# A change to a kernel

A Trainium2 kernel in raw Bass. Each change is traced through the code before it is run; then its result is given, and at the end why.

## The inputs

From the reference program:

~~~python
D_MODEL = 1024
BATCH = 1
SEQ = 1024
DEPTH = 2
DEC_BATCH = 8
DEC_SEQ = 8
PAST_LEN = 8192
PAGE_SIZE = 128
N_EVEN = (DEPTH + 1) // 2
N_ODD = DEPTH // 2
HG_HEADS = 4
HG_KDIM = 128
HG_VDIM = D_MODEL // 2 // HG_HEADS
HG_QDIM = HG_HEADS * HG_KDIM
HG_WIDTH = HG_HEADS * HG_VDIM
MLA_HEADS = 4
QK_NOPE = 128
QK_ROPE = 64
V_HEAD = 128
Q_LORA = 384
KV_LORA = 256
LAT_DIM = KV_LORA + QK_ROPE
MLA_WIDTH = MLA_HEADS * V_HEAD
MLA_SCALE = (QK_NOPE + QK_ROPE) ** -0.5
ROPE_THETA = 10000.0
Q_BLOCK = 128
NEG_BIG = -1e30
TINY = 1e-30
GLA_HEADS = 4
GLA_KEY = D_MODEL // 2
GLA_VAL = D_MODEL
GLA_HK = GLA_KEY // GLA_HEADS
GLA_HV = GLA_VAL // GLA_HEADS
GATE_RANK = 16
GATE_TAU = 16.0
D_FF = 4 * D_MODEL
CHUNK = 64
EPS = 1e-6
EVEN_SPLIT = [HG_QDIM, HG_QDIM, HG_WIDTH, HG_WIDTH, Q_LORA, KV_LORA, QK_ROPE]
EVEN_COLS = sum(EVEN_SPLIT)
ODD_SPLIT = [GLA_KEY, GLA_KEY, GLA_VAL, GLA_VAL, GATE_RANK]
ODD_COLS = sum(ODD_SPLIT)
kernel_name = 'hybrid_hgrn2_mla_gla_decode_step'
~~~

The reference program's inputs, by name, type and shape:

~~~text
x_prompt: float32 [1, 1024, 1024]
x_sample: float32 [8, 8, 1024]
cache_mla: float32 [1, 640, 128, 320]
state_hgrn: float32 [1, 8, 4, 128, 128]
state_gla: float32 [1, 8, 4, 128, 256]
page_table: int32 [8, 64]
norm_mix: float32 [2, 1024]
norm_mlp: float32 [2, 1024]
norm_final: float32 [1024]
w_in_even: float32 [1, 1024, 2752]
lower_bounds: float32 [1, 512]
hgrn_norm: float32 [1, 128]
q_norm: float32 [1, 384]
w_uq: float32 [1, 384, 768]
kv_norm: float32 [1, 256]
w_uk: float32 [1, 4, 256, 128]
w_uv: float32 [1, 4, 256, 128]
w_out_even: float32 [1, 1024, 1024]
w_in_odd: float32 [1, 1024, 3088]
w_alpha2: float32 [1, 16, 512]
b_alpha: float32 [1, 512]
gla_norm: float32 [1, 256]
w_out_odd: float32 [1, 1024, 1024]
w_up: float32 [2, 1024, 4096]
w_down: float32 [2, 4096, 1024]
~~~

## The kernel

This version passes the check below. Parts that the changes do not touch are left out, as marked.

~~~python
import math
from contextlib import ExitStack
import numpy as np
import concourse.bass as bass
from concourse import mybir
F32 = mybir.dt.float32
F32R = mybir.dt.float32r
I32 = mybir.dt.int32
ACT = mybir.ActivationFunctionType
ALU = mybir.AluOpType
AX = mybir.AxisListType
P = 128
# ... lines 13 to 15 left out
NB, TS = 8, 8
# ... lines 17 to 24 left out
Q_LORA, KV_LORA, ROPE = 384, 256, 64
LAT = KV_LORA + ROPE
PAGES = 64
# ... lines 28 to 40 left out
class Stage:
    def __init__(self, nc, name):
        self.nc, self.name, self.stack, self.sems = nc, name, ExitStack(), []
    def __enter__(self):
        return self
    def __exit__(self, *a):
        self.stack.__exit__(*a)
        self.nc.clear_and_free_semaphores(self.sems)
        self.nc.all_engine_barrier()
    def sb(self, name, shape, dt=F32):
        return self.stack.enter_context(self.nc.sbuf_tensor(f"{self.name}_{name}", shape, dt))
    def sb_twice(self, name, shape):
        rounded = self.sb(name, shape, F32R)
        size = 4 * math.prod(shape[1:])
        return rounded, self.nc.alloc_sbuf_tensor_at(f"{self.name}_{name}_plain", shape, F32, offset=self.nc.sbuf_base - size)
    def ps(self, name, shape, dt=F32):
        return self.stack.enter_context(self.nc.psum_tensor(f"{self.name}_{name}", shape, dt))
# ... lines 58 to 64 left out
    def block(self):
        return self.stack.enter_context(self.nc.Block())
# ... lines 67 to 72 left out
def keep_running(pe, K, bank, count):
    for _ in range(count):
        pe.matmul(bank[:, 0:P], K.ident[:], K.ident[:], start=True, stop=True)
# ... lines 76 to 78 left out
def load_stage(nc, K, following):
    TILES = 9
    def rows(tile):
        return P if tile < 8 else NS
    with Stage(nc, "load") as s:
        xin = s.sb("xin", [P, TILES, D])
        tp = [s.ps(f"tp{i}", [P, 4, P]) for i in range(4)]
        const_in, ident_in, xin_in = s.sem("const_in"), s.sem("ident_in"), [s.sem(f"xin_in{i}") for i in range(TILES)]
# ... lines 87 to 101 left out
        def _(pool):
            pool.memset(K.ones[:], 1.0)
# ... lines 104 to 109 left out
        def _(pe):
            pe.wait_ge(ident_in, 16)
            for tile in range(TILES):
                n, i = rows(tile), tile % 2
                pe.wait_ge(xin_in[tile], 16)
                for half in range(2):
                    if tile >= 2:
                        pe.wait_ge(copied_lo if half == 0 else copied_hi, tile - 1)
                    for k in range(4):
                        c = (4 * half + k) * P
                        last = pe.transpose(tp[2 * i + half][:, k, 0:n], xin[0:n, tile, c:c + P], K.ident[0:n, 0:n])
                    last.then_inc(turned, 1)
            pe.wait_ge(copied_hi, 8)
            keep_running(pe, K, tp[3][:, 0, :], 4)
        def copy_out(eng, copy, half, copied):
            for tile in range(TILES):
                n = rows(tile)
                eng.wait_ge(turned, 2 * tile + half + 1)
                copy(K.xT[:, 4 * half:4 * half + 4, tile * P:tile * P + n], tp[2 * (tile % 2) + half][:, :, 0:n]
                     ).then_inc(copied, 1)
        @block.scalar
        def _(act):
            act.dma_start(K.ident[:], K.c_ident).then_inc(ident_in, 16)
            for tile in range(1, TILES, 2):
                fetch(act, tile)
            copy_out(act, lambda o, x: act.activation(o, x, ACT.Copy), 0, copied_lo)
        @block.vector
        def _(dve):
            copy_out(dve, lambda o, x: dve.tensor_copy(o, x), 1, copied_hi)
def store_stage(nc, K):
    with Stage(nc, "store") as s:
        y, sq = s.sb("y", [P, 4, D]), s.sb("sq", [P, D])
        mean, root, rstd = s.sb("mean", [P, 9]), s.sb("root", [P, 9]), s.sb("rstd", [P, 9])
        weight = s.sb("weight", [P, D])
        tp = [s.ps(f"tp{i}", [P, D]) for i in range(4)]
        weight_in = s.sem("weight_in")
        turned, squared, rooted, inverted, normed = (s.sem(n) for n in ("turned", "squared", "rooted", "inverted", "normed"))
        y_out = [s.sem(f"y_out{i}") for i in range(4)]
        block = s.block()
        yp, ys = K.y_prompt, K.y_sample
        TILES = 9
        def rows(tile):
            return P if tile < 8 else NS
        @block.tensor
        def _(pe):
            for tile in range(TILES):
                if tile >= 4:
                    pe.wait_ge(normed, tile - 3)
                for k in range(KD):
                    last = pe.transpose(tp[tile % 4][0:rows(tile), k * P:(k + 1) * P],
                                        K.xT[:, k, tile * P:tile * P + rows(tile)], K.ident[:])
# ... lines 161 to 193 left out
class Norm:
    SUMS = [(0, 512), (512, 512), (1024, NS)]
    REST = KD - 1
    def __init__(self, s, K, sq, own=None):
        self.K, self.sq, self.own = K, sq, own
# ... lines 199 to 207 left out
    def pe(self, pe, parts):
# ... lines 209 to 212 left out
        for c in parts:
# ... lines 214 to 217 left out
            pe.matmul(out, self.K.ones[:], self.K.acc[:, t0:t0 + tn], start=True, stop=True).then_inc(self.mean_in, 1)
# ... lines 219 to 229 left out
        self.K, self.sq = K, sq
# ... lines 231 to 241 left out
def split_x(K, norm, x_hi, x_lo):
    def high(act, k, done):
        act.activation(x_hi[:, k, :], K.xT[:, k, :], ACT.Copy, scale=K.norms[:, norm, k:k + 1]).then_inc(done, 1)
# ... lines 245 to 248 left out
class FirstWeights:
# ... lines 250 to 254 left out
    def high(self, act, i):
        raw, hi, _ = self.half(i)
        act.activation(hi, raw, ACT.Copy).then_inc((self.half_hi, self.hi_done)[i], 1)
# ... lines 258 to 283 left out
    for step in range(KD + LAG):
# ... lines 285 to 303 left out
def mlp_stage(nc, K, name, norm, w_up, w_down, following):
# ... lines 305 to 321 left out
    with Stage(nc, name) as s:
# ... lines 323 to 341 left out
        copied, read, relued, squared, formed = (s.sem(n) for n in ("copied", "read", "relued", "squared", "formed"))
# ... lines 343 to 480 left out
        def _(act):
            def w_high(i):
# ... lines 483 to 498 left out
                act.activation(slot(i)[0], src, ACT.Copy).then_inc(whi_done, 1)
            def x_high(p):
                n = at[p]
                for kt in range(4):
                    if p in FIRST_FORMS:
                        odd, half = FIRST_FORMS[p]
                        k = 2 * kt + odd
                        act.activation(f_hi[:, n, kt, :], x_part(k, half), ACT.Copy, scale=w_norm(k)).then_inc(xhi_done, 1)
                    else:
# ... lines 508 to 511 left out
                        act.activation(f_hi[:, n, kt, :], src, ACT.Copy).then_inc(xhi_done, 1)
            def scale_b11():
                for kt in range(4):
                    act.activation(lo_plain[:, at[7], kt, :], x_part(2 * kt, 0), ACT.Copy, scale=w_norm(2 * kt)).then_inc(scaled, 1)
# ... lines 516 to 521 left out
            def copy(m, p):
                act.wait_ge(done, step_up[m, p] + 1)
                if p == 1:
# ... lines 525 to 527 left out
                    act.activation(two(b11), read_x(X[m % 2]), ACT.Copy).then_inc(copied, 1)
                elif p == 6:
                    if m:
                        act.wait_ge(out["b12"], 16 * m)
                    act.activation(two(b12), read_x(X[m % 2]), ACT.Copy).then_inc(copied, 1)
                else:
# ... lines 534 to 536 left out
                    act.activation(two(b22), read_x(Z), ACT.Copy).then_inc(copied, 1)
# ... lines 538 to 544 left out
            def a_high(b, n):
                act.wait_ge(a_in[b % 2][n], 16 * (b // 2 + 1))
                hi, _, plain = a_form(b, n)
                act.activation(hi, plain, ACT.Copy).then_inc(ahi_done, 1)
# ... lines 549 to 808 left out
        def _(pe):
# ... lines 810 to 814 left out
            def wait_low_form(p, kt):
                if p in (6, 7):
                    pe.wait_ge(xlo_pool, 4 * (6, 7).index(p) + kt + 1)
                else:
                    pe.wait_ge(xlo_dve, 4 * (1, 2, 5, 3, 4).index(p) + kt + 1)
# ... lines 820 to 844 left out
            def means():
                pe.wait_ge(last_added, 1)
                for c, (t0, tn) in enumerate(Norm.SUMS):
                    pe.matmul(mean_bank(c), K.ones[:], K.acc[:, t0:t0 + tn], start=True, stop=True).then_inc(mean_in, 1)
# ... lines 849 to 876 left out
            for v, p in DOWN:
# ... lines 878 to 886 left out
                if v % GROUPS == 0:
                    if b == 0:
                        pe.wait_ge(alo_dve, 2 * (n + 1))
                    elif n in ON_DVE:
                        pe.wait_ge(alo_dve, 2 * (N + len(ON_DVE) * (b - 1) + ON_DVE.index(n) + 1))
                    else:
                        pe.wait_ge(alo_pool, len(ON_POOL) * (b - 1) + ON_POOL.index(n) + 1)
# ... lines 894 to 896 left out
def even_stage(nc, K, M, following):
# ... lines 898 to 908 left out
    with Stage(nc, "even") as s:
# ... lines 910 to 926 left out
        M.z_stored = [16 * len(STORED[i::2]) for i in range(2)]
# ... lines 928 to 934 left out
        def store_index(g):
            return STORED.index(g)
# ... lines 937 to 973 left out
        def _(act):
            def split(g):
                i = g % 2
                act.activation(w_hi[:, i, :, :], raw[i], ACT.Copy).then_inc(hi_done, 1)
# ... lines 978 to 1090 left out
        def _(pe):
# ... lines 1092 to 1103 left out
            def mean(n, name):
# ... lines 1105 to 1107 left out
                for c, (t0, tn) in enumerate(Norm.SUMS):
# ... lines 1109 to 1111 left out
                    pe.matmul(norm.psum[c % 2][:, 0:tn], K.ones[:], sums[n][:, t0:t0 + tn], start=True, stop=True
# ... lines 1113 to 1121 left out
def latent_stage(nc, K, M):
# ... lines 1123 to 1142 left out
    with Stage(nc, "latent") as s:
# ... lines 1144 to 1182 left out
        def _(pe):
# ... lines 1184 to 1201 left out
            for h in range(HEADS):
                b = bank(("wt", h))
                for k in range(2):
                    last = pe.transpose(b[:, k * P:(k + 1) * P], M.wuk[:, 2 * h + k, :], K.ident[:])
                last.then_inc(filled, 1)
            for n in range(8):
                h, side = n // 2, n % 2
                b = bank(("kn", n))
                for k in range(2):
                    last = pe.matmul(b[:], M.wuk[:, 2 * h + k, :], M.ckv[:, k, side * 512:side * 512 + 512],
# ... lines 1212 to 1226 left out
            for n in range(9):
                b, rows = bank(("rows", n)), (P if n < 8 else NS)
                for k in range(2):
                    pe.transpose(b[0:rows, k * P:(k + 1) * P], M.ckv[:, k, n * P:n * P + rows], K.ident[:])
                pe.transpose(b[0:rows, KV_LORA:LAT], M.kpe[0:ROPE, n * P:n * P + rows], K.ident[0:ROPE, 0:ROPE]
# ... lines 1232 to 1239 left out
        def copies(eng, copy, name, done):
# ... lines 1241 to 1248 left out
            elif kind == "rows" and n < 8:
                last = copy(M.rows[:, n, :], b[:, 0:LAT])
            elif kind == "rows":
                last = copy(M.rows_new[:], b[0:NS, 0:LAT])
# ... lines 1253 to 1259 left out
        def _(act):
            def copy(o, x):
                return act.activation(o, x, ACT.Copy)
# ... lines 1263 to 1290 left out
        def _(dve):
            def turn(name):
                _, m, c = name
                t0, tn = CHUNKS[c]
                n = read_rot.index(name)
# ... lines 1296 to 1339 left out
def cached_rows(K):
    return K.cache.rearrange("g (u r) c -> (g u) (r c)", r=4)
def prompt_attention_stage(nc, K, M):
    TILES = [(h, qt) for h in range(HEADS) for qt in (range(8) if h % 2 == 0 else range(7, -1, -1))]
# ... lines 1344 to 1350 left out
    with Stage(nc, "pattn") as s:
# ... lines 1352 to 1365 left out
        pages, unit = s.sb("pages", [P, NB * PAGES], I32), s.sb("unit", [P, 1])
        table_in, index_made, starts_in, q_silu, clamped = (s.sem(n) for n in (
            "table_in", "index_made", "starts_in", "q_silu", "clamped"))
        page_in = [s.sem(f"page_in{i}") for i in range(M.AHEAD)]
        block = s.block()
        @block.sync
        def _(sp):
            sp.dma_start(pages[:], K.page_table.broadcast_to([P, NB * PAGES])).then_inc(table_in, 16)
            sp.dma_start(unit[:], K.c_unit).then_inc(table_in, 16)
            sp.dma_start(K.xT[:, 7, :], K.c_starts).then_inc(starts_in, 16)
            sp.dma_start(K.rows_prompt.rearrange("(i p) c -> p i c", p=P), M.rows[:]).then_inc(rows_out, 16)
            sp.dma_start(K.rows_sample, M.rows_new[:]).then_inc(rows_out, 16)
            for h in range(HEADS):
                sp.wait_ge(o_out, 8 * h + 8)
                sp.dma_start(K.mix[512 + h * P:512 + (h + 1) * P, 0:SEQ], o[:, h % 2, :]).then_inc(stored[h % 2], 16)
            sp.wait_ge(rows_out, 32)
        @block.gpsimd
        def _(pool):
            parts = M.index.shape[1] * P // pages.shape[1] // 8
            pool.wait_ge(table_in, 32)
            for n in range(parts):
                of = slice(32 * n, 32 * n + 32)
                pool.tensor_scalar(M.index[of, :], pages[of, n::parts], 32.0, unit[of, 0:1], ALU.mult, ALU.add
                                   ).then_inc(index_made, 1)
            pool.wait_ge(index_made, parts)
            for g in range(M.AHEAD):
                pool.indirect_dma_start(M.lat[:, g, :], None, cached_rows(K),
                                        bass.IndirectOffsetOnAxis(ap=M.index[:, g:g + 1], axis=0)).then_inc(page_in[g], 16)
            hq = K.xT[:, M.HQ, :]
            pool.tensor_tensor(hq, hq, K.xT[:, M.SIG, :], ALU.mult).then_inc(q_silu, 1)
            pool.wait_ge(q_silu, 1)
            pool.tensor_scalar(hq, hq, P ** -0.5, None, ALU.mult)
            for g in range(M.AHEAD):
                pool.wait_ge(page_in[g], 16)
        @block.vector
        def _(dve):
            def soften(n):
                (h, qt), x = TILES[n], n % 2
                dve.wait_ge(scored, n + 1)
                d = S[x][:, qt * P:(qt + 1) * P]
                dve.tensor_tensor(d, d, diag[:], ALU.add).then_inc(masked, 1)
                dve.wait_ge(masked, n + 1)
                dve.tensor_reduce(top[:, x:x + 1], S[x][:, 0:(qt + 1) * P], AX.X, ALU.max).then_inc(topped, 1)
                dve.wait_ge(topped, n + 1)
                dve.tensor_scalar(ntop[:, x:x + 1], top[:, x:x + 1], -SCALE, None, ALU.mult).then_inc(ntopped, 1)
            def divide(n):
                (h, qt), x = TILES[n], n % 2
                dve.wait_ge(expd, n + 1)
                dve.reciprocal(rden[:, x:x + 1], den[:, x:x + 1]).then_inc(inverted, 1)
# ... lines 1415 to 1439 left out
        def _(act):
# ... lines 1441 to 1447 left out
            def copy_lo(n):
# ... lines 1449 to 1453 left out
                act.activation(pT[:, x, 0:m, :], PT[:, 0:m, :], ACT.Copy).then_inc(out_lo, 1)
            def copy_o(n):
# ... lines 1456 to 1459 left out
                act.activation(o[:, h % 2, qt * P:(qt + 1) * P], O[x][:, 0:P], ACT.Copy).then_inc(o_out, 1)
            softmax(0)
            for i in range(2):
                for to, frm in ((ROPE, 0), (0, ROPE)):
                    act.activation(swapped[to:to + ROPE, i, :], M.qpe[frm:frm + ROPE, i, HALF:SEQ], ACT.Copy
# ... lines 1465 to 1473 left out
        def _(pe):
            def score(n):
# ... lines 1476 to 1485 left out
                for c, (k0, kn) in enumerate(chunks):
                    side = own if not wide(n) else c
                    of = slice(ROPE * side, ROPE * side + ROPE)
                    if side == own:
# ... lines 1490 to 1494 left out
            def turn(n):
# ... lines 1496 to 1501 left out
                for k in range(qt + 1):
                    last = pe.transpose(PT[:, k, :], p[:, x, k * P:(k + 1) * P], K.ident[:])
# ... lines 1504 to 1524 left out
def even_mix_stage(nc, K, M):
    Q = HEADS * TS
    GR, BL = 4, 4
    STEPS = NB * PAGES // (GR * BL)
    PER = STEPS // NB
    GROUPS = STEPS * GR
    RING = 12
# ... lines 1532 to 1535 left out
    ROWF = BL * LAT
# ... lines 1537 to 1559 left out
                    uses.extend((("m", h, c), "A") for c in range(NC))
                    uses.append((("S", h, 1), "D"))
        for step in range(STEPS):
            if step:
                uses.append((("p", step - 1), "A"))
            if step + 1 < STEPS:
                uses.extend((("k", step + 1, u), "D" if u in DVE_UNITS else "A") for u in range(UNITS))
            of_slot(2 * step + 1)
        uses.append((("p", STEPS - 1), "A"))
        return uses
    USES = banks_in_order()
    at = {name: n for n, (name, _) in enumerate(USES)}
    copies = {"A": 0, "D": 0}
    copied_at = {}
    for name, reader in USES:
        if name[0] not in "US":
            copies[reader] += 1
            copied_at[name] = copies[reader]
    def sigmoids_at(step):
# ... lines 1579 to 1584 stand in the diff
        fold, acc, m, den, pn, m_new, den_new = M.fold, M.acc, M.m, M.den, M.pn, M.m_new, M.den_new
        p, pT = s.sb("p", [P, 512]), s.sb("pT", [P, BL, P])
        gm, nm, alpha, gsum = (s.sb(n, [P, STEPS]) for n in ("gm", "nm", "alpha", "gsum"))
        nm_new = s.sb("nm_new", [Q, NB])
        newmask = p[0:Q, :].rearrange("q (b t) -> q b t", b=NB)
        sn = pT[0:Q, :, :].rearrange("q n t -> q (n t)").rearrange("q (b t) -> q b t", b=NB)
        hq, logf, hk, hb, soft, q_dec = (K.xT[:, i, :] for i in (M.HQ, M.LOGF, M.HK, M.HB, 4, 5))
        x = [K.xT[:, 6, :], K.xT[:, 7, :]]
        gate_sig, ho = x
        dec = s.sb("dec", [P, 2, T])
        sq, rstd = dec[:, 0, :], dec[:, 1, :]
        vg = s.sb("vg", [P, T])
        k_tok, v_tok = s.sb("k_tok", [P, C + 1, P]), s.sb("v_tok", [P, C + 1, P])
        a = s.sb("a", [P, C + 1, P])
        state, s0 = s.sb("state", [P, C, P]), s.sb("s0", [P, NB, P])
        v_own = s.sb("v_own", [NS, NB, P])
        levels, starts, own = s.sb("levels", [P, L, P], I32), s.sb("starts", [P, T]), s.sb("own", [NS, NB])
        last_dec = s.sb("last_dec", [P, C + NB])
        w_norm, lb = s.sb("w_norm", [P, 1]), M.lb
# ... lines 1604 to 1608 left out
        lat_in = [s.sem(f"lat_in{i}") for i in range(RING)]
# ... lines 1610 to 1620 left out
            "k_sig", "q_sig", "f_sig", "gate_sigged", "f_mixed", "f_clamped", "k_ready"))
        q_silu, q_ready, logged, clamped, b_made, k_diff, expb_out, k_decay = (s.sem(n) for n in (
            "q_silu", "q_ready", "logged", "clamped", "b_made", "k_diff", "expb_out", "k_decay"))
        q_dec_made, k_dec_made, diffed, decayed, x_made, paired, a_out = (s.sem(n) for n in (
            "q_dec_made", "k_dec_made", "diffed", "decayed", "x_made", "paired", "a_out"))
        s_made, h_valued, h_o_out, rstd_out, own_made, us_out = (s.sem(n) for n in (
            "s_made", "h_valued", "h_o_out", "rstd_out", "own_made", "us_out"))
        gate_made, normed, final, last_made = (s.sem(n) for n in ("gate_made", "normed", "final", "last_made"))
        s.take_over(M.o_stored)
        block = s.block()
        def row(base, h):
            return slice(base + h * P, base + (h + 1) * P)
        def half(ap, m, second):
            n = ap.shape[-1]
            return ap.rearrange("p (n m) -> p n m", m=2 * m)[:, :, m:2 * m] if second else \
                ap.rearrange("p (n m) -> p n m", m=2 * m)[:, :, 0:m]
        def width(n):
            return T if n + 1 < LS else SEQ
        def ring_slot(i):
# ... lines 1640 to 1645 stand in the diff
            return turned, at[name] + 1
        def emptied(name):
            kind, h, n = name if len(name) == 3 else (*name, 0)
            if kind == "U":
                return s_made, C * h + UC * n + UC
            if kind == "S":
                return us_out, 2 * h + n + 1
            return (read_dve if kind == "k" and n in DVE_UNITS else read_act), copied_at[name]
        @block.sync
        def _(sp):
            sp.dma_start(newmask, K.c_newmask).then_inc(mask_in, 16)
            sp.dma_start(starts[:], K.c_starts).then_inc(h_const, 16)
            sp.dma_start(levels[:], K.c_levels).then_inc(h_const, 16)
            sp.dma_start(own[:], K.c_own).then_inc(h_const, 16)
            sp.dma_start(vg[:], K.z[row(Z_I, 0), :]).then_inc(v_in, 16)
            for i in range(2):
                sp.wait_ge(M.o_stored[i], 16 * HEADS // 2)
            sp.dma_start(s0[:], K.state_hgrn[0][:, 0, :, :].rearrange("b k v -> k b v")).then_inc(s0_in, 16)
            def store_s0(h):
# ... lines 1665 to 1690 left out
            sp.wait_ge(x_made, 7 * HEADS)
            sp.wait_ge(paired, L * HEADS)
            sp.wait_ge(*filled(("d", HEADS - 1, 2)))
            sp.wait_ge(diffed, 7 * HEADS)
            sp.wait_ge(ho_stored, 16 * (HEADS - 1))
            for h in range(HEADS - 1):
                sp.dma_start(K.xT[:, h, :], K.mix[row(0, h), :]).then_inc(row_back, 16)
            for h, free in enumerate((None, None, (h_valued, 2 * HEADS), (gate_made, HEADS))):
                if free is not None:
                    sp.wait_ge(*free)
                sp.dma_start(K.xT[:, 3 + h, 0:SEQ], K.mix[row(4 * P, h), 0:SEQ]).then_inc(row_back, 16)
            store_s0(HEADS - 1)
            sp.wait_ge(state_stored, 16 * HEADS)
            sp.wait_ge(s0_stored, 16 * HEADS)
            sp.wait_ge(row_back, 16 * (2 * HEADS - 1))
        @block.gpsimd
        def _(pool):
            with nc.allow_non_contiguous_dma(reason="norm weights, once"):
                pool.dma_start(w_norm[:], K.hgrn_norm[0].rearrange("(c p) -> p c", p=P)).then_inc(h_norm, 16)
            def fetch(step):
                for j in range(GR):
                    g = step * GR + j
                    pool.indirect_dma_start(ring_slot(g % RING), None, cached_rows(K),
                                            bass.IndirectOffsetOnAxis(ap=index[:, g:g + 1], axis=0)).then_inc(lat_in[g % RING], 16)
            def prepare_q(h):
                pool.wait_ge(q_sig, h)
                pool.tensor_tensor(hq, hq, soft, ALU.mult).then_inc(q_silu, 1)
                pool.wait_ge(q_silu, h)
                pool.tensor_scalar(hq, hq, P ** -0.5, None, ALU.mult).then_inc(q_ready, 1)
            def difference(h, n):
                if n == 0:
                    if h:
                        pool.wait_ge(b_made, h)
                        pool.wait_ge(*filled(("m", h - 1, NC - 1)))
                if n == 1 and h:
                    pool.wait_ge(normed, h)
                if n >= 2:
                    pool.wait_ge(x_made, 7 * h + n - 1)
                w, d = width(n), LEVELS[n]
                blocks = hb[:, 0:w].rearrange("p (n m) -> p n m", m=2 * d)
                pool.tensor_tensor(dec[:, n % 2, 0:w].rearrange("p (n m) -> p n m", m=2 * d), blocks,
                                   blocks[:, :, d - 1:d].broadcast_to([P, w // (2 * d), 2 * d]),
                                   ALU.subtract).then_inc(diffed, 1)
            def own_values(h):
                pool.wait_ge(*emptied(("v", h, 2)))
# ... lines 1736 to 1762 left out
                slot(2 * step)
                if step and step + 2 < STEPS:
                    pool.wait_ge(valued, step)
                    fetch(step + 2)
                slot(2 * step + 1)
        @block.tensor
        def _(pe):
            def bank(name):
                if at[name] >= KT:
                    pe.wait_ge(*emptied(USES[at[name] - KT][0]))
                return bank_of(name)
            def turn_keys(step, u):
                b = bank(("k", step, u))
                side, part_of = u // 5, u % 5
                if part_of == 0:
                    for j in (2 * side, 2 * side + 1):
                        g = step * GR + j
                        if g >= M.AHEAD:
# ... lines 1781 to 1787 stand in the diff
                pe.wait_ge(*emptied(("k", step, ACT_UNITS[-1])))
                pe.wait_ge(*emptied(("k", step, DVE_UNITS[-1])))
                if step:
                    pe.wait_ge(expd, step)
                for f, part_of in enumerate(FORMS):
                    odd = f // 3
                    for j in range(GR):
                        end = pe.matmul(S[j * Q:(j + 1) * Q, odd * 256:(odd + 1) * 256], q[:, f, b, :],
                                        keys[:, 5 * (j // 2) + part_of, (j % 2) * 256:(j % 2) * 256 + 256],
                                        start=(f == 0), stop=(f == len(FORMS) - 1))
                end.then_inc(scored, 1)
            def turn_p(step):
                b = bank(("p", step))
                pe.wait_ge(expd, step + 1)
                for n in range(BL):
                    end = pe.transpose(b[:, n * P:(n + 1) * P], p[:, n * P:(n + 1) * P], K.ident[:])
                end.then_inc(turned, 1)
            def value(step):
# ... lines 1806 to 1813 left out
                for r in range(BL):
                    for j in range(GR):
                        end = pe.matmul(O[j * Q:(j + 1) * Q, 0:KV_LORA], pT[:, place[r], j * Q:(j + 1) * Q],
                                        latents(step, j)[:, r * LAT:r * LAT + KV_LORA], start=(r == 0), stop=(r == BL - 1))
                end.then_inc(valued, 1)
            def turn_tokens(h, kind, src):
                for g in range(3):
                    b = bank((kind, h, g))
                    for i in range(4 if g < 2 else 1):
                        t0 = (4 * g + i) * P
                        tn = min(P, T - t0)
                        end = pe.transpose(b[0:tn, i * P:(i + 1) * P], src[:, t0:t0 + tn], K.ident[:])
# ... lines 1826 to 1871 left out
            def head_end(h):
# ... lines 1873 to 1879 left out
                for c, (t0, tn) in enumerate(CHUNKS):
                    b = bank(("m", h, c))
                    pe.matmul(b[:, 0:tn], K.ones[:], sq[:, t0:t0 + tn], start=True, stop=True).then_inc(turned, 1)
# ... lines 1883 to 1932 left out
        def _(act):
            def copy_keys(step, u):
# ... lines 1935 to 1937 left out
                act.activation(keys[:, u, :], bank_of(("k", step, u))[:], ACT.Copy).then_inc(read_act, 1)
# ... lines 1939 to 1948 left out
            def copy_p(step):
# ... lines 1950 to 1954 left out
                act.activation(pT[:].rearrange("p n q -> p (n q)"), bank_of(("p", step))[:], ACT.Copy).then_inc(read_act, 1)
# ... lines 1956 to 1989 left out
            def copy_tokens(h, kind, tok):
                for g in range(3):
                    act.wait_ge(*filled((kind, h, g)))
                    b = bank_of((kind, h, g))
                    if g < 2:
                        act.activation(tok[:, 4 * g:4 * g + 4, :].rearrange("p c k -> p (c k)"), b[:], ACT.Copy
                                       ).then_inc(read_act, 1)
                    else:
                        act.activation(tok[0:NS, C, :], b[0:NS, 0:P], ACT.Copy).then_inc(read_act, 1)
# ... lines 1999 to 2007 left out
            def head_out(h):
                act.wait_ge(a_out, L * h + L)
                act.wait_ge(h_valued, 2 * h + 1)
                act.activation(ho[:, 0:SEQ], HB[:].rearrange("p c t -> p (c t)"), ACT.Copy)
                act.activation(sq[:, 0:SEQ], HB[:].rearrange("p c t -> p (c t)"), ACT.Square)
                act.wait_ge(h_valued, 2 * h + 2)
                act.activation(ho[:, SEQ:T], o_sample, ACT.Copy)
# ... lines 2015 to 2048 left out
            def shift(form, to, chunk, frm):
                act.activation(q[to:to + ROPE, form, :, :],
                               M.qs[frm:frm + ROPE, chunk, :, :, :].rearrange("p b h t -> p b (h t)"), ACT.Copy).then_inc(q_made, 1)
# ... lines 2052 to 2090 left out
        def _(dve):
# ... lines 2092 to 2096 left out
            def maxima(step):
                col, before = slice(step, step + 1), slice(step - 1, step)
                dve.wait_ge(scored, step + 1)
                out = m if step % PER == 0 else gm
                dve.tensor_reduce(out[:, col], S[:], AX.X, ALU.max).then_inc(gm_made, 1)
                dve.wait_ge(gm_made, step + 1)
                if step % PER == 0:
                    dve.tensor_scalar(nm[:, col], m[:, col], -SCALE, None, ALU.mult).then_inc(topped, 1)
                else:
                    dve.tensor_tensor(m[:, col], m[:, before], gm[:, col], ALU.max)
                    dve.tensor_scalar(nm[:, col], gm[:, col], m[:, before], -SCALE, ALU.max, ALU.mult).then_inc(topped, 1)
            def gather(step):
                col, before = slice(step, step + 1), slice(step - 1, step)
# ... lines 2110 to 2116 left out
                dve.scalar_tensor_tensor(out=den[:, col], in0=den[:, before], scalar=alpha[:, col], in1=gsum[:, col],
                                         op0=ALU.mult, op1=ALU.add)
                dve.scalar_tensor_tensor(out=acc[:, b, :], in0=acc[:, b, :], scalar=alpha[:, col], in1=O[:, 0:KV_LORA],
# ... lines 2120 to 2170 left out
            def keep(h, li):
                dve.wait_ge(paired, L * h + li + 1)
                if li == 0:
                    if h:
                        dve.wait_ge(h_valued, 2 * h)
                    for g in range(2):
                        dve.copy_predicated(a[:, 4 * g:4 * g + 4, :], levels[:, 0:1, :].broadcast_to([P, 4, P]),
                                            HB[:, 4 * g:4 * g + 4, :])
                    dve.copy_predicated(a[0:NS, C, 0:NS], levels[0:NS, 0, 0:NS], pair[0]).then_inc(a_out, 1)
                    return
                d = LEVELS[li - 1]
                n = P // (2 * d)
                dve.wait_ge(a_out, L * h + li)
                end = dve.copy_predicated(
                    a[:, 0:C, :].rearrange("p c (n m) -> p c n m", m=2 * d)[:, :, :, d:2 * d],
                    half(levels[:, li, :], d, True).unsqueeze(1).broadcast_to([P, C, n, d]),
                    HB[:].rearrange("p c (n m) -> p c n m", m=2 * d)[:, :, :, d:2 * d])
                if li < LS:
                    end = dve.copy_predicated(half(a[0:NS, C, 0:NS], d, True), half(levels[0:NS, li, 0:NS], d, True),
                                              half(pair[li % 2], d, True))
                end.then_inc(a_out, 1)
# ... lines 2192 to 2228 left out
            def slot(n, last_keys=None):
                for h in range(HEADS):
# ... lines 2231 to 2241 left out
                    if own_slot == (4 if h else 7):
                        keep(h, 0)
                    if 8 <= own_slot <= 14:
                        keep(h, own_slot - 7)
# ... lines 2246 to 2264 left out
            dve.tensor_tensor(fold[:], K.ident[:, 0:Q], K.ident[:, Q:2 * Q], ALU.add).then_inc(fold_made, 1)
            for n in (2, 3):
                dve.wait_ge(fold_made, n - 1)
                dve.tensor_tensor(fold[:], fold[:], K.ident[:, n * Q:(n + 1) * Q], ALU.add).then_inc(fold_made, 1)
# ... lines 2269 to 2299 left out
def odd_stage(nc, K, G, following):
# ... lines 2301 to 2333 left out
    with Stage(nc, "odd") as s:
# ... lines 2335 to 2422 left out
        def _(act):
            def split(g):
                i, w = g % 2, cols(g)
                act.activation(w_hi[:, i, :, 0:w], raw[i][:, :, 0:w], ACT.Copy).then_inc(hi_done, 1)
# ... lines 2427 to 2607 left out
def gla_stage(nc, K, G):
# ... lines 2609 to 2653 left out
    with Stage(nc, "gla") as s:
# ... lines 2655 to 2802 left out
        def _(pe):
# ... lines 2804 to 2823 left out
            def turn_keys(h):
                pe.wait_ge(k_in, 16 * h + 16)
                for g in range(3):
                    b = bank(("k", h, g))
                    for n in range(4 if g < 2 else 1):
                        t0 = (4 * g + n) * P
                        tn = min(P, T - t0)
                        end = pe.transpose(b[0:tn, n * P:(n + 1) * P], k_dec[:, t0:t0 + tn], K.ident[:])
                    end.then_inc(filled, 1)
            def turn_values(h):
                pe.wait_ge(v_in, 16 * h + 16)
                for g in range(5):
                    b = bank(("v", h, g))
                    for n in range(4 if g < 4 else 2):
# ... lines 2838 to 2840 left out
                        end = pe.transpose(b[0:tn, n * P:(n + 1) * P], v[:, vc, t0:t0 + tn], K.ident[:])
# ... lines 2842 to 2851 left out
            def values(h, part):
                vc, side = part // 2, part % 2
# ... lines 2854 to 2856 left out
                for n in range(4):
                    c = 4 * side + n
# ... lines 2859 to 2884 left out
            def means(h):
                pe.wait_ge(o_summed, h + 1)
                for c, (t0, tn) in enumerate(CHUNKS):
                    pe.matmul(bank(("m", h, c))[:, 0:tn], K.ones[:], early_sq[:, 0, t0:t0 + tn], start=True, stop=True
# ... lines 2889 to 2909 left out
        def _(act):
            def value_out(h, part):
                vc, side = part // 2, part % 2
                b, t = bank_of(("o", h, part)), slice(side * 512, side * 512 + 512)
# ... lines 2914 to 2918 left out
                act.activation(o_of(h)[:, vc, t], b[:], ACT.Copy).then_inc(o_read, 1)
                act.activation(sq_of(h)[:, vc, t], b[:], ACT.Square).then_inc(read_act, 1)
            def sample_out(h):
# ... lines 2922 to 2925 left out
                act.activation(o_of(h)[:, :, SEQ:T], b, ACT.Copy)
# ... lines 2927 to 2929 left out
            def copy_keys(h):
                for g in range(3):
# ... lines 2932 to 2935 left out
                    if g < 2:
                        act.activation(k_tok[:, 4 * g:4 * g + 4, :].rearrange("p c k -> p (c k)"), b[:], ACT.Copy
                                       ).then_inc(read_act, 1)
                    else:
                        act.activation(k_tok[0:NS, C, :], b[0:NS, 0:P], ACT.Copy).then_inc(read_act, 1)
            def copy_values(h):
# ... lines 2942 to 2944 left out
                for g in range(5):
                    wait_filled(act, ("v", h, g))
                    b = bank_of(("v", h, g))
                    if g < 4:
                        act.activation(v_tok[:, 2 * g:2 * g + 2, :].rearrange("p c k -> p (c k)"), b[:], ACT.Copy
                                       ).then_inc(read_act, 1)
                    else:
                        act.activation(v_tok[0:NS, C, :], b[0:NS, 0:V], ACT.Copy).then_inc(read_act, 1)
# ... lines 2953 to 2979 left out
        def _(dve):
            def keep(h, li):
                dve.wait_ge(paired, L * h + li + 1)
                a_h = a[:, h % 2, :, :]
                if li == 0:
                    if h >= 2:
                        wait_filled(dve, ("os", h - 2, 0))
                    else:
                        dve.wait_ge(cleared, h + 1)
                    for g in range(2):
                        dve.copy_predicated(a_h[:, 4 * g:4 * g + 4, :], levels[:, 0:1, :].broadcast_to([P, 4, P]),
                                            HB[:, 4 * g:4 * g + 4, :])
                    dve.copy_predicated(a_h[0:NS, C, 0:NS], levels[0:NS, 0, 0:NS], pair[0]).then_inc(a_out, 1)
                    return
                d = LEVELS[li - 1]
                n = P // (2 * d)
                dve.wait_ge(a_out, L * h + li)
                end = dve.copy_predicated(
                    a_h[:, 0:C, :].rearrange("p c (n m) -> p c n m", m=2 * d)[:, :, :, d:2 * d],
                    half(levels[:, li, :], d, True).unsqueeze(1).broadcast_to([P, C, n, d]),
                    HB[:].rearrange("p c (n m) -> p c n m", m=2 * d)[:, :, :, d:2 * d])
                if li < LS:
                    end = dve.copy_predicated(half(a_h[0:NS, C, 0:NS], d, True), half(levels[0:NS, li, 0:NS], d, True),
                                              half(pair[li % 2], d, True))
                end.then_inc(a_out, 1)
# ... lines 3005 to 3052 left out
            for p in range(HEADS + 1):
                for i in range(SLOTS):
                    if p < HEADS:
                        keep(p, i)
# ... lines 3057 to 3065 left out
def even_out_stage(nc, K, M, following):
    N, GR = KD, 4
# ... lines 3068 to 3070 left out
    def count(g, c):
        return ORDER.index((g, c)) + 1 if g < 2 else 3 * g + c + 1
    with Stage(nc, "evenout") as s:
# ... lines 3074 to 3127 left out
        def _(act):
            def high(k):
                act.activation(x_hi[:, k, columns(k)], K.xT[:, SLOT[k], columns(k)], ACT.Copy).then_inc(xhi_done, 1)
            def split(g):
# ... lines 3132 to 3134 left out
                act.activation(w_hi[:, g % 2, :, :], raw[g % 2], ACT.Copy).then_inc(hi_done, 1)
# ... lines 3136 to 3145 left out
            for b in range(NB):
                end = act.activation(M.pn[:, b, :], M.pn[:, b, :], ACT.Copy, scale=share_new[:, b:b + 1])
            end.then_inc(pn_shared, 1)
            act.wait_ge(joined, 1)
            act.activation(ot[:, 0, :], A[:, 0:KV_LORA], ACT.Copy).then_inc(joined_out, 1)
            high(4)
            act.wait_ge(ot_made, 1)
            act.activation(outT[:, 0, :, :].rearrange("p h (b t) -> p b h t", b=NB),
                           A[:, 0:NB * Q].rearrange("p (b h t) -> p b h t", b=NB, h=HEADS), ACT.Copy).then_inc(ot_out, 1)
# ... lines 3155 to 3157 left out
            act.activation(x_hi[:, HEADS:KD, SEQ:T], o, ACT.Copy).then_inc(xhi_done, 1)
# ... lines 3159 to 3164 left out
        def _(dve):
# ... lines 3166 to 3175 left out
            dve.tensor_tensor(part[:].rearrange("b (j q) -> b j q", q=Q), maxima,
                              top[:].unsqueeze(1).broadcast_to([NB, GR + 1, Q]), ALU.subtract).then_inc(merged, 1)
# ... lines 3178 to 3186 left out
            dve.tensor_tensor(weight[:].rearrange("b (j q) -> b j q", q=Q), weight[:].rearrange("b (j q) -> b j q", q=Q),
                              total[:, 1:2, :].broadcast_to([NB, GR + 1, Q]), ALU.mult).then_inc(weighed, 1)
# ... lines 3189 to 3219 left out
        def _(pe):
# ... lines 3221 to 3237 left out
            pe.transpose(A[0:NB, 0:P], M.m[:, ends], K.ident[:])
            pe.transpose(A[0:NB, P:P + Q], M.m_new[:], K.ident[0:Q, 0:Q])
            pe.transpose(A[0:NB, 256:256 + P], M.den[:, ends], K.ident[:])
            pe.transpose(A[0:NB, 256 + P:256 + P + Q], M.den_new[:], K.ident[0:Q, 0:Q]).then_inc(last_turned, 1)
# ... lines 3242 to 3245 left out
            pe.transpose(A[:, 0:NB], weight[:, 0:P], K.ident[0:NB, 0:NB])
            pe.transpose(A[0:Q, 256:256 + NB], weight[:, P:P + Q], K.ident[0:NB, 0:NB]).then_inc(back_turned, 1)
            early(0, 1)
            pe.wait_ge(pn_shared, 1)
            for b in range(NB):
                end = pe.transpose(B[0:NS, b * Q:(b + 1) * Q], M.pn[:, b, :], K.ident[0:Q, 0:Q])
# ... lines 3252 to 3256 left out
            for r, to in enumerate((A, B)):
                for j in range(GR):
                    pe.matmul(to[j * Q:(j + 1) * Q, 0:KV_LORA], sel[:, GR * r + j, :], M.acc[:, GR * r + j, :], start=True, stop=False)
                for j in range(GR):
                    end = pe.matmul(to[j * Q:(j + 1) * Q, 0:KV_LORA], pnT[:, GR * r + j, :], M.rows_new[0:NS, 0:KV_LORA],
# ... lines 3262 to 3267 left out
            for c, to in enumerate((A, B)):
                for r in range(2):
                    end = pe.transpose(to[:, r * P:(r + 1) * P], ot[:, r, c * P:(c + 1) * P], K.ident[:])
# ... lines 3271 to 3295 left out
def odd_out_stage(nc, K, G, following):
    N, VC, LAST = KD, 2, 6
    V = VC * P
    with Stage(nc, "oddout") as s:
# ... lines 3300 to 3343 left out
        def _(act):
            def high(k):
                if k >= LAST:
                    act.wait_ge(final, k - LAST + 1)
                act.activation(x_hi[:, k, :], K.xT[:, k, :], ACT.Copy).then_inc(xhi_done, 1)
            def split(g):
# ... lines 3350 to 3352 left out
                act.activation(w_hi[:, g % 2, :, :], raw[g % 2], ACT.Copy).then_inc(hi_done, 1)
# ... lines 3354 to 3411 left out
        def _(pe):
            def means(parts):
                pe.wait_ge(o_summed, 1)
                for c in parts:
# ... lines 3416 to 3418 left out
                    pe.matmul(mean[c % 2][:, 0:tn], K.ones[:], G.last_sq[:, 0, t0:t0 + tn], start=True, stop=True
# ... lines 3420 to 3440 left out
                    means((0, 1))
            for g in range(2, N):
                pe.wait_ge(lo_done, g + 1)
                for c, (t0, tn) in enumerate(CHUNKS):
                    pe.wait_ge(evacuated, 3 * (g - 2) + c + 1)
                    for k in range(KD):
                        last = mm3(pe, bank[g % 2][c][:, 0:tn], w_hi[:, g % 2, k, :], w_lo[:, g % 2, k, :],
                                   x_hi[:, k, t0:t0 + tn], x_lo[:, k, t0:t0 + tn], k == 0, k == KD - 1)
                    last.then_inc(summed, 1)
            pe.wait_ge(logged, NC)
            keep_running(pe, K, mean[0], 4)
def first_mixers(nc, K, between, following):
    with ExitStack() as stack:
        M = Kit()
        def keep(on, name, shape, dt=F32):
            return on.enter_context(nc.sbuf_tensor(f"mla_{name}", shape, dt))
        M.wuv, M.rows_new = keep(stack, "wuv", [P, 2, HEADS, P]), keep(stack, "rows_new", [NS, LAT])
        M.ckv_new, M.kpe_new = keep(stack, "ckv_new", [P, 2, NS]), keep(stack, "kpe_new", [P, NS])
        M.qs = keep(stack, "qs", [P, 3, NB, HEADS, TS])
# ... lines 3460 to 3466 stand in the diff
            M.cos, M.sin, M.rot = (keep(prompt, n, [P, w]) for n, w in (("cos", T), ("sin", T), ("rot", P)))
            even_stage(nc, K, M, between)
            M.ckv, M.kpe = K.xT[:, 3:5, :], K.xT[:, 5, :]
            M.rows, M.qn, M.qpe = (keep(prompt, n, w) for n, w in (
                ("rows", [P, 8, LAT]), ("qn", [P, HEADS, T]), ("qpe", [P, 2, T])))
            M.kn, M.v = keep(prompt, "kn", [P, HEADS, SEQ]), keep(prompt, "v", [P, 8, HEADS * P])
            latent_stage(nc, K, M)
            prompt_attention_stage(nc, K, M)
        Q, M.PER = HEADS * TS, PAGES // 16
        M.fold, M.acc = keep(stack, "fold", [P, Q]), keep(stack, "acc", [P, NB, KV_LORA])
        M.m, M.den = keep(stack, "m", [P, NB * M.PER]), keep(stack, "den", [P, NB * M.PER])
        M.pn, M.m_new, M.den_new = keep(stack, "pn", [Q, NB, NS]), keep(stack, "m_new", [Q, NB]), keep(stack, "den_new", [Q, NB])
        even_mix_stage(nc, K, M)
        even_out_stage(nc, K, M, following)
def second_mixer(nc, K, between, following):
    with ExitStack() as stack:
        G = Kit()
        def keep(name, shape, dt=F32):
            return stack.enter_context(nc.sbuf_tensor(f"gla_{name}", shape, dt))
        G.FB = 8
        G.f, G.starts = keep("f", [P, G.FB, T]), keep("starts", [P, T])
        G.last_dec, G.own = keep("last_dec", [P, HEADS, SEQ // P + NB]), keep("own", [NS, NB])
        L = len(LEVELS) + 1
        G.levels = G.starts[:, 0:L * P].bitcast(I32).rearrange("p (l t) -> p l t", l=L)
        G.w_norm, G.rstd = keep("w_norm", [P, 2]), keep("rstd", [P, T])
        G.last_gate, G.last_sq, G.last_o = (G.f[:, i:i + 2, :] for i in (0, 2, 4))
        odd_stage(nc, K, G, between)
        gla_stage(nc, K, G)
        odd_out_stage(nc, K, G, following)
def program(nc, K):
    with ExitStack() as stack:
# ... lines 3498 to 3504 stand in the diff
            return w[:, 0:P].rearrange("(k p) n -> p k n", p=P)
        even_in, even_out, odd_out = K.w_in_even[0], K.w_out_even[0], K.w_out_odd[0]
        odd_in = K.w_in_odd[0][:, G_R:G_R + P]
        load_stage(nc, K, columns(even_in))
        first_mixers(nc, K, columns(even_out), columns(K.w_up[0]))
        mlp_stage(nc, K, "mlp0", 1, K.w_up[0], K.w_down[0], columns(odd_in))
        second_mixer(nc, K, columns(odd_out), columns(K.w_up[1]))
        mlp_stage(nc, K, "mlp1", 3, K.w_up[1], K.w_down[1], None)
        store_stage(nc, K)
def constants():
    f = np.float32
    pos = np.concatenate([np.arange(SEQ)] + [PAGES * P + np.arange(TS)] * NB)
    inv = (ROPE_THETA ** (-np.arange(ROPE // 2) / (ROPE // 2))).astype(f)
    ang = (pos.astype(f)[None, :] * inv[:, None]).astype(np.float64)
    cos = np.tile(np.cos(ang), (4, 1)).astype(f)
    sin = np.tile(np.concatenate([-np.sin(ang), np.sin(ang)]), (2, 1)).astype(f)
    rot = np.zeros((P, P), f)
    rot[np.arange(P) ^ (ROPE // 2), np.arange(P)] = 1
    i = np.arange(P)
# ... lines 3524 to 3529 left out
    starts = np.ones((P, T), f)
    starts[:, 0:SEQ:P] = 0
    starts[:, SEQ::TS] = 0
    return dict(c_ident=np.eye(P, dtype=f), c_cos=cos, c_sin=sin, c_rot=rot, c_causal=causal,
                c_newmask=np.where(seen, 0, NEG).astype(f), c_levels=np.stack(pairs, 1).astype(np.int32),
                c_starts=starts, c_own=(tok[:, None] // TS == np.arange(NB)[None, :]).astype(f),
                c_unit=(i % 32).astype(f)[:, None])
OUTPUTS = dict(y_prompt=(1, SEQ, D), y_sample=(NB, TS, D), mla_rows_prompt=(1, 1, SEQ, LAT),
               mla_rows_sample=(1, NB, TS, LAT), hgrn_state_prompt=(1, 1, HEADS, P, P),
# ... lines 3539 to 3541 left out
    K = Kit()
    K.x_prompt, K.x_sample = a["x_prompt"][0], a["x_sample"].rearrange("b t d -> (b t) d")
    K.cache, K.page_table = a["cache_mla"][0], a["page_table"].rearrange("(a b) p -> a (b p)", a=1)
    K.state_hgrn, K.state_gla = a["state_hgrn"], a["state_gla"]
    K.norm_mix, K.norm_mlp, K.norm_final = a["norm_mix"], a["norm_mlp"], a["norm_final"]
    K.w_in_even, K.w_out_even, K.w_in_odd, K.w_out_odd = a["w_in_even"], a["w_out_even"], a["w_in_odd"], a["w_out_odd"]
    K.w_up, K.w_down, K.w_uq, K.w_uk, K.w_uv = a["w_up"], a["w_down"], a["w_uq"], a["w_uk"], a["w_uv"]
    K.q_norm, K.kv_norm, K.hgrn_norm, K.gla_norm = a["q_norm"], a["kv_norm"], a["hgrn_norm"], a["gla_norm"]
    K.lower_bounds, K.w_alpha2, K.b_alpha = a["lower_bounds"], a["w_alpha2"], a["b_alpha"]
    K.c_ident, K.c_cos, K.c_sin, K.c_rot, K.c_causal = a["c_ident"], a["c_cos"], a["c_sin"], a["c_rot"], a["c_causal"]
    K.c_newmask, K.c_levels, K.c_starts, K.c_own = a["c_newmask"], a["c_levels"], a["c_starts"], a["c_own"]
    K.c_unit = a["c_unit"]
    K.z = nc.dram_tensor("projections", [Z_ROWS, T], F32, kind="Internal").ap()
    K.mix = nc.dram_tensor("mixed", [D, T], F32, kind="Internal").ap()
    K.forms = nc.dram_tensor("forms", [HEADS, len(LEVELS) + 2, P, T], F32, kind="Internal").ap()
    K.hidden = nc.dram_tensor("hidden", [len(PRODUCTS), FF // (2 * P), P, T // 2], F32, kind="Internal").ap()
    K.x_save = nc.dram_tensor("residual", [P, KD, T], F32, kind="Internal").ap()
    K.y_prompt, K.y_sample = o["y_prompt"][0], o["y_sample"].rearrange("b t d -> (b t) d")
    K.rows_prompt = o["mla_rows_prompt"][0, 0]
    K.rows_sample = o["mla_rows_sample"][0].rearrange("b t c -> (b t) c")
    K.hgrn_prompt, K.hgrn_sample = o["hgrn_state_prompt"][0, 0], o["hgrn_state_sample"][0]
    K.gla_prompt, K.gla_sample = o["gla_state_prompt"][0, 0], o["gla_state_sample"][0]
# ... lines 3564 to 3575 left out
~~~

## The check

Each version is built for the chip and then run in the instruction-level simulator with its race detector on. The run must end, and the outputs must be finite and agree with the reference within bounds. A version can fail by a data race, a semaphore race, a deadlock, NaN or inf, wrong values, a read of memory that it has not written, or a refusal by the build. The simulator fills memory that was never written with NaN and refuses most reads of bytes that still belong to an earlier tile.

## Change 1, to the kernel above

~~~diff
--- before.py
+++ after.py
@@ -1579,6 +1579,7 @@
         return any(2 * step + LEAD - SLOTS * h == 14 for h in range(HEADS))
     with Stage(nc, "mix") as s:
         lat = s.sb("lat", [P, RING - M.AHEAD, ROWF])
+        lat_r = nc.alloc_sbuf_tensor_at("mix_lat_r", [P, RING - M.AHEAD, ROWF], F32R, offset=nc.sbuf_base - 4 * (RING - M.AHEAD) * ROWF)
         keys = s.sb("keys", [P, UNITS, 512])
         index = M.index
         q = s.sb("q", [P, 6, NB, Q])
@@ -1640,6 +1641,9 @@
             return M.lat[:, i, :] if i < M.AHEAD else lat[:, i - M.AHEAD, :]
         def latents(step, j):
             return ring_slot((step * GR + j) % RING)
+        def latents_r(step, j):
+            i = (step * GR + j) % RING
+            return M.lat_r[:, i, :] if i < M.AHEAD else lat_r[:, i - M.AHEAD, :]
         def bank_of(name):
             return KB[at[name] % KT]
         def filled(name):
@@ -1781,7 +1785,7 @@
                             pe.wait_ge(lat_in[g % RING], 16 * (g // RING + (g % RING >= M.AHEAD)))
                 for i in range(4):
                     col = (i % 2) * 2 * LAT + part_of * P
-                    end = pe.transpose(b[:, i * P:(i + 1) * P], latents(step, 2 * side + i // 2)[:, col:col + P], K.ident[:])
+                    end = pe.transpose(b[:, i * P:(i + 1) * P].bitcast(F32R), latents_r(step, 2 * side + i // 2)[:, col:col + P], K.ident_r[:])
                 end.then_inc(turned, 1)
             def score(step):
                 b = step // PER
@@ -3460,7 +3464,9 @@
         M.AHEAD = 4
         M.HQ, M.LOGF, M.HK, M.HB, M.SIG = 0, 1, 2, 3, 6
         M.lb = keep(stack, "lb", [P, 5, HEADS])
-        M.lat, M.index = keep(stack, "lat", [P, M.AHEAD, 4 * LAT]), keep(stack, "index", [P, NB * PAGES // 4], I32)
+        M.lat = keep(stack, "lat", [P, M.AHEAD, 4 * LAT])
+        M.lat_r = nc.alloc_sbuf_tensor_at("mla_lat_r", [P, M.AHEAD, 4 * LAT], F32R, offset=nc.sbuf_base - 4 * M.AHEAD * 4 * LAT)
+        M.index = keep(stack, "index", [P, NB * PAGES // 4], I32)
         with ExitStack() as prompt:
             M.diag = keep(prompt, "diag", [P, P])
             M.w_uq, M.wuk = keep(prompt, "w_uq", [P, 3, HEADS, 192]), keep(prompt, "wuk", [P, 2 * HEADS, P])
@@ -3498,7 +3504,9 @@
         def keep(name, shape, dt=F32):
             return stack.enter_context(nc.sbuf_tensor(name, shape, dt))
         K.xT = keep("xT", [P, KD, T])
-        K.ident, K.ones = keep("ident", [P, P]), keep("ones", [P, P])
+        K.ident = keep("ident", [P, P])
+        K.ident_r = nc.alloc_sbuf_tensor_at("ident_r", [P, P], F32R, offset=nc.sbuf_base - 4 * P)
+        K.ones = keep("ones", [P, P])
         K.norms, K.eps = keep("norms", [P, 4, KD]), keep("eps", [P, 1])
         K.first, K.acc = keep("first", [P, KD * P]), keep("acc", [P, T])
         def columns(w):
~~~

### Trace

1. The diff, hunk by hunk.
- Hunk 1: allocates `lat_r`, float32r, shape [128, 8, 1280], at `nc.sbuf_base - 4 * (RING - M.AHEAD) * ROWF`, directly after `lat`.
- Hunk 2: adds `latents_r(step, j)`, which picks `M.lat_r` for ring slots 0 to 3 and `lat_r` for slots 4 to 11.
- Hunk 3: the four transposes of `turn_keys` in `even_mix_stage` write `b[...]` bitcast to float32r and read `latents_r` and `K.ident_r`. The bank `b`, the waits and the increment of `turned` are unchanged.
- Hunk 4: allocates `M.lat_r`, float32r, [128, 4, 1280], between `M.lat` and `M.index`.
- Hunk 5: allocates `K.ident_r`, float32r, [128, 128], between `K.ident` and `K.ones`.

2. Do the new tensors cover the bytes of their twins? `sb_twice` shows the idiom: it allocates a tensor, forms `size = 4 * math.prod(shape[1:])`, and places the second name at `nc.sbuf_base - size`. So `sbuf_base` stands at the end of the latest allocation.
- `lat`: `ROWF = BL * LAT` = 4 × 320 = 1280 elements, 8 slots, 4 × 8 × 1280 = 40,960 bytes. The offset subtracts 4 × 8 × 1280 = 40,960.
- `M.lat`: [128, 4, 1280], 20,480 bytes. The offset subtracts `4 * M.AHEAD * 4 * LAT` = 4 × 4 × 4 × 320 = 20,480.
- `K.ident`: 128 × 4 = 512 bytes. The offset subtracts `4 * P` = 512.
Each alias call stands directly after its twin's allocation, since hunks 4 and 5 split the paired assignments for this purpose. All offsets are multiples of 4, as the Trainium skill, "SBUF — State Buffer", demands for a 4-byte element. No space is added.

3. Are the indices the same as before? `latents_r` repeats `ring_slot((step * GR + j) % RING)`. With GR = 4, RING = 12 and STEPS = 512 / 16 = 32:
- step 0: g = 0 to 3, slots 0 to 3, `M.lat_r[:, 0..3]`.
- step 1: g = 4 to 7, `lat_r[:, 0..3]`.
- step 3: g = 12 to 15, slots 0 to 3 again.
- step 31: g = 124 to 127, slots 4 to 7, `lat_r[:, 0..3]`.
Columns: `col = (i % 2) * 2 * LAT + part_of * P`; the largest is 640 + 512 = 1152, and 1152 + 128 = 1280 ends exactly on the row. The bounds hold.

4. Is the read-after-write order kept? The wait is `pe.wait_ge(lat_in[g % RING], 16 * (g // RING + (g % RING >= M.AHEAD)))` for g ≥ 4. For g = 4 it is 16, the first fetch into slot 4. For g = 12 it is 16 × (1 + 0) = 16, the first increment of `lat_in[0]`, since g = 0 was counted on `page_in[0]`. For g = 127 it is 16 × (10 + 1) = 176, the eleventh fetch into slot 7. Slots 0 to 3 of step 0 are covered by `pool.wait_ge(page_in[g], 16)` and the barrier in `Stage.__exit__`. Refilling is gated by `pool.wait_ge(valued, step)` before `fetch(step + 2)`, and `valued` sits on a later TensorE matmul than the transposes of that step. The diff leaves all of these lines as they are, so no race or deadlock enters through ordering.

5. Who writes the bytes under the new names? The search over the printed code gives:
- `K.ident_r`: no writer. The only load is `act.dma_start(K.ident[:], K.c_ident).then_inc(ident_in, 16)`, under the name `ident`, as float32.
- `M.lat_r`: no writer. The gathers write `M.lat[:, g, :]` in `prompt_attention_stage` and `ring_slot(g % RING)` in `fetch`.
- `lat_r`: no writer. `fetch` writes `lat[:, i - M.AHEAD, :]`.
The left-out lines come from the passing version and cannot name tensors that the diff creates. So the first new transpose, step 0, unit 0, reads `M.lat_r[:, 0, 0:128]` and `K.ident_r[:]`, two tensors that no instruction ever wrote by name.

6. Does a read under a second name count as a read of another tile's bytes? The simulator refuses most reads of bytes that still belong to an earlier tile. The kernel's own pair from `sb_twice` bears on this: `a_high` waits on `a_in`, takes `hi, _, plain = a_form(b, n)` and runs `act.activation(hi, plain, ACT.Copy)`. There the plain name is what is read after the load. The lines that show which name TensorE then reads, and who last wrote it, are left out. The printed lines show no instance of bytes written under one name and read under the other. Here that is what happens on every schedule: the bytes were last written as `ident` and `mla_lat`, and are read as `ident_r` and `mla_lat_r`. Nothing printed closes this suspicion.

7. Are the operands legal for the build? The transposes take a float32r data operand, a float32r identity and a float32r output in PSUM. The Trainium skill, "PSUM — Partial Sum Buffer", states that a transpose writes its input dtype uncast and that PSUM writes start with a 4-byte dtype; the bitcast makes output and input agree, and 128 columns × 4 bytes at offsets 0, 512, 1024, 1536 stay inside one 2 KiB bank. A second question is the origin of the float32r data. The Trainium skill, "DMA: Bandwidth & Descriptors", states that a DMA into a float32r destination always casts, which marks float32r as a form produced by a conversion. The passing kernel produces its high parts with explicit copies such as `act.activation(w_hi[:, i, :, :], raw[i], ACT.Copy)`. The new operands receive raw float32 bytes with no such producer. Whether the build rejects a float32r transpose, or a float32r operand without a rounding producer, the Trainium skill does not say. A refusal stays possible and unproven.

8. The readers of the bank. `copy_keys` reads `bank_of(("k", step, u))[:]` as float32 from the same PSUM tensor; a bitcast keeps the tensor's name, so ownership is unchanged there. `bank()` still waits on `emptied(...)` before the first transpose, and `end.then_inc(turned, 1)` still rides on the fourth.

9. Values. If the reads are let through and the bytes are shared, the keys pass through TensorE as float32r. How many mantissa bits a float32r transpose keeps, the Trainium skill does not say. The hi and lo split of weights in `mm3` indicates that a single float32r pass is coarser than float32, so the decode scores could lose precision, while `value` still reads `latents` in float32. This can only appear at the final comparison.

10. Weighing. Addresses, bounds, waits and banks close in steps 2 to 4 and 8. A build refusal would come first in time, but no printed rule establishes it. The read of step 5 is certain on every schedule and is met at the first transpose of `turn_keys`, on `M.lat_r` and `K.ident_r`. Rounding error ranks last. The forecast is that the simulator refuses that read as bytes belonging to another tensor, with a build refusal next in likelihood and a pass after that.

Verdict before the run: it reads memory that it has not written, or goes out of bounds (chance of passing: 27 in 100).

### Result

The version read memory that it had not written, or went out of bounds.

~~~text
RuntimeError: Attempt to read data for sbuf tensor ident_r_49 (id: 8) accessed memory that's potentially conflicting with
  - ident (line 3505, 
~~~

## Trying a fix

Step 5 of the trace found this fault, and step 6 how the simulator takes it. The message shows `ident_r_49` (id 8) read over bytes of `ident` (line 3505) before it is cut. `M.lat_r` and `lat_r` have no writer under their names either. The repair reads float32r under the written tensors' names.

~~~diff
--- before.py
+++ after.py
@@ -1580,5 +1580,4 @@
     with Stage(nc, "mix") as s:
         lat = s.sb("lat", [P, RING - M.AHEAD, ROWF])
-        lat_r = nc.alloc_sbuf_tensor_at("mix_lat_r", [P, RING - M.AHEAD, ROWF], F32R, offset=nc.sbuf_base - 4 * (RING - M.AHEAD) * ROWF)
         keys = s.sb("keys", [P, UNITS, 512])
         index = M.index
@@ -1643,6 +1642,5 @@
             return ring_slot((step * GR + j) % RING)
         def latents_r(step, j):
-            i = (step * GR + j) % RING
-            return M.lat_r[:, i, :] if i < M.AHEAD else lat_r[:, i - M.AHEAD, :]
+            return latents(step, j).bitcast(F32R)
         def bank_of(name):
             return KB[at[name] % KT]
@@ -1786,5 +1784,5 @@
                 for i in range(4):
                     col = (i % 2) * 2 * LAT + part_of * P
-                    end = pe.transpose(b[:, i * P:(i + 1) * P].bitcast(F32R), latents_r(step, 2 * side + i // 2)[:, col:col + P], K.ident_r[:])
+                    end = pe.transpose(b[:, i * P:(i + 1) * P].bitcast(F32R), latents_r(step, 2 * side + i // 2)[:, col:col + P], K.ident[:].bitcast(F32R))
                 end.then_inc(turned, 1)
             def score(step):
@@ -3466,5 +3464,4 @@
         M.lb = keep(stack, "lb", [P, 5, HEADS])
         M.lat = keep(stack, "lat", [P, M.AHEAD, 4 * LAT])
-        M.lat_r = nc.alloc_sbuf_tensor_at("mla_lat_r", [P, M.AHEAD, 4 * LAT], F32R, offset=nc.sbuf_base - 4 * M.AHEAD * 4 * LAT)
         M.index = keep(stack, "index", [P, NB * PAGES // 4], I32)
         with ExitStack() as prompt:
@@ -3506,5 +3503,4 @@
         K.xT = keep("xT", [P, KD, T])
         K.ident = keep("ident", [P, P])
-        K.ident_r = nc.alloc_sbuf_tensor_at("ident_r", [P, P], F32R, offset=nc.sbuf_base - 4 * P)
         K.ones = keep("ones", [P, P])
         K.norms, K.eps = keep("norms", [P, 4, KD]), keep("eps", [P, 1])
~~~

The transposes now read `ident`, `mla_lat` and `mix_lat` under the names that the DMAs wrote, so the reported ownership conflict goes. Addresses, waits and space stay the same. The new risk is the build: it can now see that float32 DMAs produce the bytes of a float32r operand and may refuse them as unrounded. A coarser float32r pass could also miss the bounds. The first risk weighs more. Chance of passing: 57 in 100.

The patched version was refused by the build.

~~~text
DOES NOT COMPILE: [INTERNAL_ERROR] [NCC_INLA001] Unhandled exception with message: === BIR verification failed ===
Reason: Instruction output is consumed by FP32r matmult I-4963 but is not rounded to FP32r
Instruction: I-173
Opcode: DMACopy
Instruction Source: (DMACopy: I-173)Source Kernel "kernel:"File "kernel.py",line 132
Output index: 0
Argument AP:
Access Pattern: [[128,128],[1,128]]
Offset: 0
Memory Location: {ident}@SB<0,51328>(128x512)#Internal DebugInfo: <ident||[128, 128]>
[cut]
~~~

### A second try, on top of the first

The `ident_r_49` conflict is gone; the build now refuses what it hid, so the first patch fell short. The message, cut after its first frames, says that DMACopy I-173, kernel line 132, writes `ident` (128x512) unrounded and FP32r matmult I-4963 consumes it. That is the load of `K.c_ident`, and change 1's float32r transpose is the consumer; the earlier aliases had no writer to examine. The gathers write `lat` and `M.lat` as float32 and would likely be refused next. The repair gives every operand a float32r producer. A 512-byte `ident_r`, copied by GpSimd behind its own semaphore, serves the identity, whose original stays float32. A second latent copy would cost 20,480 bytes per step, so the gathers cast into float32r rings, and `value` reads them as float32.

~~~diff
--- before.py
+++ after.py
@@ -1579,5 +1579,6 @@
         return any(2 * step + LEAD - SLOTS * h == 14 for h in range(HEADS))
     with Stage(nc, "mix") as s:
-        lat = s.sb("lat", [P, RING - M.AHEAD, ROWF])
+        lat = s.sb("lat", [P, RING - M.AHEAD, ROWF], F32R)
+        ident_r = s.sb("ident_r", [P, P], F32R)
         keys = s.sb("keys", [P, UNITS, 512])
         index = M.index
@@ -1627,4 +1628,5 @@
             "s_made", "h_valued", "h_o_out", "rstd_out", "own_made", "us_out"))
         gate_made, normed, final, last_made = (s.sem(n) for n in ("gate_made", "normed", "final", "last_made"))
+        ident_made = s.sem("ident_made")
         s.take_over(M.o_stored)
         block = s.block()
@@ -1640,7 +1642,7 @@
             return M.lat[:, i, :] if i < M.AHEAD else lat[:, i - M.AHEAD, :]
         def latents(step, j):
+            return ring_slot((step * GR + j) % RING).bitcast(F32)
+        def latents_r(step, j):
             return ring_slot((step * GR + j) % RING)
-        def latents_r(step, j):
-            return latents(step, j).bitcast(F32R)
         def bank_of(name):
             return KB[at[name] % KT]
@@ -1710,4 +1712,5 @@
             with nc.allow_non_contiguous_dma(reason="norm weights, once"):
                 pool.dma_start(w_norm[:], K.hgrn_norm[0].rearrange("(c p) -> p c", p=P)).then_inc(h_norm, 16)
+            pool.tensor_copy(ident_r[:], K.ident[:]).then_inc(ident_made, 1)
             def fetch(step):
                 for j in range(GR):
@@ -1776,4 +1779,5 @@
             def turn_keys(step, u):
                 b = bank(("k", step, u))
+                pe.wait_ge(ident_made, 1)
                 side, part_of = u // 5, u % 5
                 if part_of == 0:
@@ -1784,5 +1788,5 @@
                 for i in range(4):
                     col = (i % 2) * 2 * LAT + part_of * P
-                    end = pe.transpose(b[:, i * P:(i + 1) * P].bitcast(F32R), latents_r(step, 2 * side + i // 2)[:, col:col + P], K.ident[:].bitcast(F32R))
+                    end = pe.transpose(b[:, i * P:(i + 1) * P].bitcast(F32R), latents_r(step, 2 * side + i // 2)[:, col:col + P], ident_r[:])
                 end.then_inc(turned, 1)
             def score(step):
@@ -3463,5 +3467,5 @@
         M.HQ, M.LOGF, M.HK, M.HB, M.SIG = 0, 1, 2, 3, 6
         M.lb = keep(stack, "lb", [P, 5, HEADS])
-        M.lat = keep(stack, "lat", [P, M.AHEAD, 4 * LAT])
+        M.lat = keep(stack, "lat", [P, M.AHEAD, 4 * LAT], F32R)
         M.index = keep(stack, "index", [P, NB * PAGES // 4], I32)
         with ExitStack() as prompt:
~~~

Each float32r transpose operand now has a writer with a float32r output: the GpSimd copy or a casting gather, which the GpSimd queue allows. The copy waits on nothing and TensorE waits for its one increment, so no cycle forms. Risks remain: an indirect gather may not be allowed to cast, 512 bytes and one semaphore may not fit beside left-out allocations, and rounded latents in `value` may miss the bounds. The cast and the rounding weigh most. Chance of passing: 50 in 100.

The patched version passed the check.

The run confirms the patch as a whole: the ownership conflict and the build's refusal are gone, and the outputs stay within bounds with the gathers casting; the patched version was not run on a chip. It gives up the full float32 latents that `value` read before. No run tested the ring hunks alone, so the second try's "would likely be refused next" is unproven.

## Why change 1 failed

Two rules decide the case. The first comes from the first message and the check: the simulator refuses most reads, under another tensor allocated over them, of bytes that still belong to the tensor they were last written under. The second comes from the build's message on the first try: a `DMACopy` from a kernel input into the tensor that a float32r matmult reads must itself give float32r output.

The passing kernel met both, since `turn_keys` transposed in float32 and read `K.ident[:]` and `latents(step, ...)` under the names that were loaded. `ident_r` broke the first rule. While the aliases stood, the build saw no float32 writer for them, so the second fault stayed hidden.

For the reported fault only the checker objects: by the offset, the alias holds the loaded identity, ordered by the `load_stage` barrier. How a chip treats these float32r operands is not run.

The trace in hindsight. Steps 5 and 6 decided it: "`K.ident_r`: no writer", and bytes written as `ident` read as `ident_r`.

Step 2 inferred the meaning of `sbuf_base` from `sb_twice`; the conflict with `ident` confirms the overlap. Step 6 leaned on left-out lines for `a_form`, and step 9 on the unprinted `mm3`.

Step 7's doubt proved sound: the build accepts a float32r transpose, but the first try shows that it refuses an identity which a float32 DMA wrote. Step 9's doubt is settled for the simulator only: the patched version, whose gathers cast the latents for both keys and values, stays within bounds. The latent aliases, unnamed in the printed part of the first message, are absent from the patched version.

To carry over. When a change adds a tensor with `alloc_sbuf_tensor_at` over existing bytes to read them in another dtype, look for a write under the new name before its first read. For float32r, look also at the dtype of the writer's output. Here a `.bitcast` of the DMA-loaded `ident` was refused by the build, and a separate float32r tensor filled by a copy, with float32r rings filled by the gathers, passed.
